# Two transformer blocks with several attentions, convolution and product-key expert mixture

A Trainium2 kernel in raw Bass, and a series of changes to it. Each change is traced through the code, then its result is given.

The kernel runs 256 tokens as two tiles of 128 through two transformer blocks and a final normalisation, with the residual stream kept in `X`. The sync engine streams weights through a ring of five slots, the tensor engine fills PSUM banks, and the scalar and vector engines empty them under the per-bank semaphores `filled` and `emptied`. Each normalisation of `X` is shared: the scalar engine puts sums of squares and roots into one column per norm and token tile, and the vector engine computes `var` and `rstd`, ordered by `sumsq_done`, `var_done` and `root_done`. The last stage runs 16 groups, one per token tile and head: the vector engine picks 16 experts by product keys, GPSIMD gathers their rows, the scalar engine builds diagonal weights, and the tensor engine sums the mix. Counting semaphores such as `experts_ready`, `u_in`, `u_free`, `mixw_done` and `diag_done` order these groups.

## The inputs

The reference program's inputs, by name, type and shape:

~~~text
x: float32 [1, 256, 1024]
norm_mix: float32 [1, 1024]
w_in: float32 [1, 1024, 4808]
w_up_a: float32 [1, 512, 1024]
w_up_b: float32 [1, 512, 1024]
w_out: float32 [1, 1024, 1024]
norm_ffn: float32 [1, 1024]
w_gate: float32 [1, 1024, 2816]
w_up: float32 [1, 1024, 2816]
w_down: float32 [1, 2816, 1024]
norm_final: float32 [1024]
norm1_g_2: float32 [1024]
w_in_2: float32 [1024, 1792]
q_norm_g_2: float32 [64]
k_norm_g_2: float32 [64]
conv_dw_2: float32 [31, 1, 512]
conv_b_2: float32 [512]
conv_ln_g_2: float32 [512]
conv_ln_b_2: float32 [512]
w_out_2: float32 [1024, 1024]
norm2_g_2: float32 [1024]
peer_wq_2: float32 [1024, 2048]
peer_keys_2: float32 [2, 128, 128]
peer_u_2: float32 [16384, 1024]
peer_v_2: float32 [16384, 1024]
final_g_2: float32 [1024]
~~~

## The kernel

This version passes the check below. Parts that the changes do not touch are left out, as marked.

~~~python
from contextlib import ExitStack
import numpy as np
import concourse.bass as bass
from concourse import mybir
F32 = mybir.dt.float32
U32 = mybir.dt.uint32
ALU = mybir.AluOpType
ACT = mybir.ActivationFunctionType
AX_X = mybir.AxisListType.X
P = 128
T = 256
TT = T // P
D = 1024
KD = D // P
HD = 64
NH = 8
FF = 2816
KF = FF // P
TOPK = 64
TAPS = 31
PAD = (TAPS - 1) // 2
NKEY = 128
NEXP = NKEY * NKEY
ETOP = 16
NGATE = 2 * KD
CC = 4
EPS = 1e-6
NNORM = 6
TURNED = (0, 1, 3, 4)
SCALE = HD ** -0.5
IDX_SCALE = (HD ** -0.5) * (NH ** -0.5)
MASKED = -1e30
TAKEN = -3e38
SLOT = 4096
RING = 5
WEIGHTS = (["qi", "qb", "qa", "ka", "va", "ga0", "ga1", "gb0", "gb1", "upa", "upb", "wo0", "wo1"]
           + [f"ff{j}" for j in range(KF // 2)] + [f"dn{j}" for j in range(6)]
           + ["q2", "ca", "cg", "wp0", "wp1"] + [f"wq{j}" for j in range(4)])
NSLOT = len(WEIGHTS)
SMALL = 3 * HD + NH
C_ID, C_COS, C_SIN, C_ACOS, C_ASIN = 0, 128, 256, 384, 512
C_MEAN, C_IOTA, C_LOGC, C_CAUSAL = 640, 768, 784, 784 + 512
NCONST = 784 + 1024
G_NORM, G_QK, G_TAP, G_CONV, G_KEYS = 0, 32, 160, 160 + CC * TAPS, 160 + CC * TAPS + 3 * CC
NPARAM = G_KEYS + 2 * NKEY
def constants():
    c = np.zeros((P, NCONST), np.float32)
    c[:, C_ID:C_ID + P] = np.eye(P)
    half = HD // 2
    freq = (np.float32(10000.0) ** (-np.arange(half, dtype=np.float32) / np.float32(half))).astype(np.float32)
    quarter = HD // 4
    afreq = (np.float32(10000.0) ** (-np.arange(quarter, dtype=np.float32) / np.float32(quarter))).astype(np.float32)
    for t in range(TT):
        pos = np.arange(t * P, (t + 1) * P)
        ang = pos.astype(np.float32)[:, None] * freq
        c[:, C_COS + t * HD:C_COS + (t + 1) * HD] = np.concatenate([np.cos(ang)] * 2, 1)
        c[:, C_SIN + t * HD:C_SIN + (t + 1) * HD] = np.concatenate([-np.sin(ang), np.sin(ang)], 1)
        row, col = (pos // 64).astype(np.float32)[:, None] * afreq, (pos % 64).astype(np.float32)[:, None] * afreq
        c[:, C_ACOS + t * HD:C_ACOS + (t + 1) * HD] = np.concatenate(
            [np.cos(row)] * 2 + [np.cos(col)] * 2, 1)
        c[:, C_ASIN + t * HD:C_ASIN + (t + 1) * HD] = np.concatenate(
            [-np.sin(row), np.sin(row), -np.sin(col), np.sin(col)], 1)
        q, k = pos[:, None], np.arange(T)[None, :]
        dist = q - k
        count = ((dist >= 0) & (dist <= P)).astype(np.int64)
        for dilation in (4, 16):
            count += (dist >= 0) & (dist % dilation == 0)
        c[:, C_LOGC + t * T:C_LOGC + (t + 1) * T] = np.where(count > 0, np.log(np.maximum(count, 1)), MASKED)
        c[:, C_CAUSAL + t * T:C_CAUSAL + (t + 1) * T] = np.where(dist >= 0, 0.0, MASKED)
    c[:, C_MEAN:C_MEAN + P] = 1.0 / (CC * P)
    c[:, C_IOTA:C_IOTA + 16] = np.arange(16)
    return c
class Psum:
    POOLS = {"D": (0, 1, 2), "S": (3, 4), "T": (5, 6)}
    def __init__(self, banks, filled, emptied):
        self.banks, self.filled, self.emptied = banks, filled, emptied
        self.at, self.order, self.uses, self.turn = {}, [], [0] * 8, dict.fromkeys(self.POOLS, 0)
        self.started = 0
    def plan(self, pool, name, bank=None):
        if bank is None:
            bank = self.POOLS[pool][self.turn[pool] % len(self.POOLS[pool])]
            self.turn[pool] += 1
        self.at[name] = (bank, self.uses[bank])
        self.order.append(name)
        self.uses[bank] += 1
    def bank(self, name):
        return self.banks[self.at[name][0]]
    def start(self, pe, name, freed=None):
        assert self.order[self.started] == name, (self.order[self.started], name)
        self.started += 1
        b, n = self.at[name]
        if freed:
            pe.wait_ge(*freed)
        elif n:
            pe.wait_ge(self.emptied[b], n)
        return self.banks[b]
    def fill(self, ins, name):
        ins.then_inc(self.filled[self.at[name][0]], 1)
    def full(self, eng, name):
        b, n = self.at[name]
        eng.wait_ge(self.filled[b], n + 1)
        return self.banks[b]
    def empty(self, ins, name):
        ins.then_inc(self.emptied[self.at[name][0]], 1)
    def copied(self, eng, name):
        b, n = self.at[name]
        eng.wait_ge(self.emptied[b], n + 1)
def units(kind):
    return [(kind, t, j) for t in range(TT) for j in range(NH // 2)]
def pair_of(j):
    h = 4 * (j // 2) + j % 2
    return (h, h + 2)
IDX_UNITS = [(0, (0, 2, 4, 6)), (0, (1, 3, 5, 7))] + [(1, pair_of(j)) for j in range(NH // 2)]
def nkeys(kind, t):
    return TT if kind == "G" else t + 1
def plan_psum(ps):
    def norm(i):
        for t in range(TT):
            for half in range(2):
                ps.plan("ST"[half], ("norm", i, t, half))
# ... lines 121 to 180 left out
    ps.plan("D", ("mean",))
    ps.plan("D", ("var",))
    for t in range(TT):
        for half in range(2):
            ps.plan("D", ("out2", t, half))
    norm(3)
    for h in range(NH):
        ps.plan("D", ("query", h))
        if h:
            ps.plan("S", ("match", h - 1))
    ps.plan("S", ("match", NH - 1))
    for t in range(TT):
        for half in range(2):
            ps.plan(None, ("mix", t, half), bank=(0, 1, 2, 5)[t * 2 + half])
def kernel_body(nc, x_in, stream, w_small, consts_in, params_in, norm_final, norm2_g, final_g,
                           peer_u, peer_v, out):
    with ExitStack() as ctx:
        def sb(name, shape, dt=F32):
            return ctx.enter_context(nc.sbuf_tensor(name, shape, dt))
        def sem(name):
            return ctx.enter_context(nc.semaphore(name))
        arena = sb("arena", [P, 32 * D])
        weight = [arena[:, r * SLOT:(r + 1) * SLOT] for r in range(RING)]
        gates = arena[:, RING * SLOT:RING * SLOT + NGATE * T].rearrange("p (c t) -> p c t", t=T)
# ... lines 205 to 225 left out
        X = sb("residual", [P, TT, D])
# ... lines 227 to 232 left out
        params = sb("params", [P, NPARAM])
        gain2 = sb("gain2", [P, D])
        tmp = gain2[:, :].rearrange("p (b n) -> p b n", b=2)
        work = sb("work", [P, 7168])
        S_sb = work[:, 0:1024].rearrange("p (b n) -> p b n", b=2)
        E_sb = work[:, 1024:2048].rearrange("p (b n) -> p b n", b=2)
        PT = work[:, 2048:3072].rearrange("p (b n) -> p b n", b=2)
        relu = work[:, 3072:4096].rearrange("p (b n) -> p b n", b=2)
        score = work[:, 4096:4608].rearrange("p (t n) -> p t n", t=TT)
        selected = work[:, 4608:5120].rearrange("p (t n) -> p t n", t=TT)
        small_w = work[:, 5120:5120 + KD * SMALL].rearrange("p (k n) -> p k n", k=KD)
        assert KD * SMALL <= 2048
        match = work[:, 0:4096].rearrange("p (g n) -> p g n", g=TT * NH)
        diag = work[:, 4096:6144].rearrange("p (i n) -> p i n", i=ETOP)
        query = work[:, 6144:7168].rearrange("p (b w t) -> p b w t", b=2, w=2)
        y_tok = work[:, 5120:5120 + NH * HD]
        sumsq = sb("sumsq", [P, 2 * NNORM])
        var = sb("var", [P, 2 * NNORM])
        root = sb("root", [P, 2 * NNORM])
        rstd = sb("rstd", [P, 2 * NNORM])
        flag = sb("flag", [P, 1])
        wi = sb("wi", [P, TT, NH])
        top8 = sb("top8", [P, 8])
        negmax = sb("negmax", [P, 3, TT, NH])
        den = sb("den", [P, 3, TT, NH])
        rden = sb("rden", [P, 3, TT, NH])
        head_ss = sb("head_ss", [P, 2, NH])
        head_var = sb("head_var", [P, 2, NH])
        head_root = sb("head_root", [P, 2, NH])
        head_rstd = sb("head_rstd", [P, 2, NH])
        turn_tab = sb("turn_tab", [P, TT, 4, HD])
        s_work = gain2[:, 0:4 * NKEY].rearrange("p (s w n) -> p s w n", s=2, w=2)
        s_top = sb("s_top", [P, 2, ETOP])
        s_idx = sb("s_idx", [P, 2, ETOP], U32)
        cand = gain2[:, 4 * NKEY:4 * NKEY + 512].rearrange("p (s n) -> p s n", s=2)
        c_top = sb("c_top", [P, 2, ETOP])
        c_pos = sb("c_pos", [P, ETOP], U32)
# ... lines 270 to 284 left out
        def table(at, t, n=HD):
            return consts[:, at + t * n:at + (t + 1) * n]
        filled = [sem(f"filled_bank{b}") for b in range(7)]
        emptied = [sem(f"emptied_bank{b}") for b in range(7)]
        banks = [ctx.enter_context(nc.psum_tensor(f"bank{b}", [P, 512], F32)) for b in range(8)]
        y_bank = banks[7]
        ps = Psum(banks, filled, emptied)
        plan_psum(ps)
        weight_in = [sem(f"weight_in{r}") for r in range(RING)]
        x_in_done = [sem(f"x_in{t}") for t in range(TT)]
        consts_done = sem("consts_in")
        small_done = sem("small_in")
        gain2_done = sem("gain2_in")
        norm_final_done = sem("norm_final_in")
        final_done = sem("final_gain_in")
        sumsq_done = sem("sumsq_done")
        var_done = sem("var_done")
        residual_done = sem("residual_done")
        merged_done = sem("merged_done")
        root_done = sem("root_done")
        normed = sem("normed")
        rotated_done = sem("rotated_done")
        relu_used = sem("relu_used")
# ... lines 308 to 338 left out
        def weight_ready(eng, name):
            n = WEIGHTS.index(name)
            eng.wait_ge(weight_in[n % RING], 16 * (n // RING + 1))
            return weight[n % RING]
        block = ctx.enter_context(nc.Block())
        @block.sync
        def _(sp):
            for t in range(TT):
                sp.dma_start(X[:, t, :], x_in[t * P:(t + 1) * P, :]).then_inc(x_in_done[t], 16)
            sp.dma_start(consts[:, :], consts_in).then_inc(consts_done, 16)
            sp.dma_start(params[:, :], params_in).then_inc(consts_done, 16)
            last = {"qi": ("qi", 1), "qb": ("qb", 1), "qa": ("qa", 1), "ka": ("ka", 1), "va": ("va", 1),
                    "ga0": ("gate", 1), "ga1": ("gate", 3), "gb0": ("gate", 5), "gb1": ("gate", 7),
                    "upa": ("up", KD - 1), "upb": ("up", KD - 1), "wo0": ("out", 1, 0), "wo1": ("out", 1, 1),
                    "dn5": ("kv2", 1), "q2": ("q2", 1), "ca": ("conv", CC - 1), "cg": ("conv", CC - 1),
                    "wp0": ("out2", 1, 0), "wp1": ("out2", 1, 1)}
            for n, name in enumerate(WEIGHTS):
                if n >= RING:
                    before = WEIGHTS[n - RING]
                    if before in last:
                        ps.full(sp, last[before])
                    elif before.startswith("ff"):
                        ps.full(sp, ("ffu", int(before[2:])))
                    else:
                        sp.wait_ge(down_read, int(before[2:]) + 1)
                sp.dma_start(weight[n % RING], stream[n]).then_inc(weight_in[n % RING], 16)
                if name == "qi":
                    sp.dma_start(small_w, w_small).then_inc(small_done, 16)
                if name == "dn0":
                    sp.wait_ge(merged_done, KD)
                    sp.dma_start(gain2[:, :], norm_final).then_inc(norm_final_done, 16)
                if name == "wq0":
                    ps.full(sp, ("out2", 0, 0))
                    sp.dma_start(gain2[:, :], norm2_g).then_inc(gain2_done, 16)
                    sp.dma_start(final_gain, final_g).then_inc(final_done, 16)
            for t in range(TT):
                sp.wait_ge(fout_done, t + 1)
                sp.dma_start(out[t * P:(t + 1) * P, :], X[:, t, :]).then_inc(out_done, 16)
            sp.wait_ge(out_done, 16 * TT)
        @block.tensor
        def _(pe):
            mm = nc.tensor.matmul
            def normed_turn(i):
                for t in range(TT):
                    pe.wait_ge(normed, TT * i + t + 1)
                    for half in range(2):
                        name = ("norm", i, t, half)
# ... lines 386 to 393 left out
            def tokens(block_name, t, w, n):
                bank = ps.start(pe, (block_name, t))
                for k in range(KD):
                    ins = mm(bank[:, 0:n], hT[:, k, t * P:(t + 1) * P], w[:, k, 0:n], start=k == 0, stop=k == KD - 1)
                ps.fill(ins, (block_name, t))
            def cols(name, n=512):
                return weight_ready(pe, name)[:, 0:KD * n].rearrange("p (k n) -> p k n", n=n)
            def turn(source, name, n):
                bank = ps.start(pe, name)
                for c in range(n):
                    ins = nc.tensor.transpose(bank[:, c * P:(c + 1) * P], source(c), ident)
                ps.fill(ins, name)
            def turn_queries(name, b, count):
                for t in range(TT):
                    pe.wait_ge(rotated_done, count + t)
                    turn(lambda c: rotated[:, b, t, c * P:(c + 1) * P], ("turn", name, t), 4)
# ... lines 410 to 427 left out
            def index_unit(n):
                t, heads = IDX_UNITS[n]
                nk = (t + 1) * P
                bank = ps.start(pe, ("index", n))
                for i, h in enumerate(heads):
                    rows = slice(HD * (h % 2), HD * (h % 2) + HD)
                    ins = mm(bank[:, i * nk:(i + 1) * nk], qT["qi"][rows, h // 2, t * P:(t + 1) * P],
                             kT[rows, 0, 0:nk], start=True, stop=True)
                ps.fill(ins, ("index", n))
# ... lines 437 to 451 left out
            def gate_fill(f):
                w = weight_ready(pe, ("ga0", "ga1", "gb0", "gb1")[f // 2])
                w = w.rearrange("p (k n) -> p k n", k=KD)
                bank = ps.start(pe, ("gate", f))
                for c in range(2):
                    at = ((2 * f + c) % 4) * P
                    for k in range(KD):
                        ins = mm(bank[:, c * T:(c + 1) * T], w[:, k, at:at + P], hT[:, k, :], start=k == 0, stop=k == KD - 1)
                ps.fill(ins, ("gate", f))
# ... lines 461 to 493 left out
            def turn_y(kind, index, t):
                pe.wait_ge(y_emptied, 2 * index + t + 1)
                turn(lambda c: y_tok[:, c * P:(c + 1) * P], ("y", kind, t), 4)
# ... lines 497 to 517 left out
            def project(name, w0, w1, source):
                w = [weight_ready(pe, n).rearrange("p (k n) -> p k n", k=KD) for n in (w0, w1)]
                for t in range(TT):
                    for half in range(2):
                        bank = ps.start(pe, (name, t, half))
                        for k in range(KD):
                            ins = mm(bank[:, :], source[:, k, t * P:(t + 1) * P], w[half][:, k, :],
                                     start=k == 0, stop=k == KD - 1)
                        ps.fill(ins, (name, t, half))
            pe.wait_ge(merged_done, KD)
            project("out", "wo0", "wo1", merged)
            normed_turn(1)
# ... lines 530 to 613 left out
            for t in range(TT):
# ... lines 615 to 617 left out
                with pe.Fori(t * NH, (t + 1) * NH, 1) as g:
                    for b in range(4):
                        pe.wait_ge(v_in[b], (g + 1) * 64)
                        pe.wait_ge(diag_done, g * 4 + (b + 1))
                        for i in range(4 * b, 4 * b + 4):
                            for half in range(2):
# ... lines 624 to 627 left out
        def _(act):
            activation = nc.scalar.activation
            steps = [0]
            def settle(ins):
                steps[0] += 1
                ins.then_inc(act_step, 1)
                act.wait_ge(act_step, steps[0])
            def norm_sums(i):
                for t in range(TT):
                    if i == 0:
                        act.wait_ge(x_in_done[t], 16)
                    else:
                        act.wait_ge(residual_done, TT * (i - 1) + t + 1)
                    activation(hT[:, 4 * t:4 * t + 4, :].rearrange("p c t -> p (c t)"), X[:, t, :], ACT.Square,
                               accum_out=sumsq[:, TT * i + t:TT * i + t + 1]).then_inc(sumsq_done, 1)
                    act.wait_ge(var_done, TT * i + t + 1)
                    activation(root[:, TT * i + t:TT * i + t + 1], var[:, TT * i + t:TT * i + t + 1],
                               ACT.Sqrt).then_inc(root_done, 1)
            def copy_turned(name, out_ap):
                bank = ps.full(act, name)
                ps.empty(activation(out_ap, bank[:, :].rearrange("p (c t) -> p c t", c=4), ACT.Copy), name)
            def index_relu(n):
                bank = ps.full(act, ("index", n))
                if n >= 2:
                    act.wait_ge(relu_used, n - 1)
                ps.empty(activation(relu[:, n % 2, :], bank[:, :], ACT.Relu), ("index", n))
# ... lines 654 to 704 left out
            ps.copied(act, ("gate", 5))
            for half in range(2):
                part = gates.rearrange("p (g c) t -> p g (c t)", g=2)[:, :, half * 4 * T:(half + 1) * 4 * T]
                activation(part, part, ACT.Sigmoid).then_inc(gate_done, 1)
            norm_sums(1)
            for j in range(KF // 2):
                bank = ps.full(act, ("ffg", j))
                ps.empty(activation(ff[:, 2 * j:2 * j + 2, :], bank[:, :].rearrange("p (c t) -> p c t", c=2), ACT.Silu), ("ffg", j))
            norm_sums(2)
            norm_sums(3)
            for n in range(2 * TT):
                t = n % TT
                name, cols = (("kv2", t), 2 * HD) if n < TT else (("q2", t), NH * HD)
                bank = ps.full(act, name)
                if n >= 2:
                    act.wait_ge(head_var_done, n - 1)
                activation(relu[:, n % 2, 0:cols], bank[:, 0:cols], ACT.Square).then_inc(head_sq_done, 1)
                act.wait_ge(head_var_done, n + 1)
                nh = cols // HD
                activation(head_root[:, n % 2, 0:nh], head_var[:, n % 2, 0:nh], ACT.Sqrt).then_inc(head_root_done, 1)
            for c in range(CC):
                bank = ps.full(act, ("conv", c))
                activation(conv_b[:, c, :], bank[:, T:2 * T], ACT.Sigmoid).then_inc(conv_sig, 1)
            name = ("turn", "k2")
            ps.empty(activation(kT[:, :, :].rearrange("p w t -> p (w t)"), ps.full(act, name)[:, :], ACT.Copy), name)
            for t in range(TT):
                copy_turned(("turn", "q2", t), qT["q2"][:, :, t * P:(t + 1) * P])
            attention("G", 2, 0, 0)
            act.wait_ge(center_done, 1)
            activation(conv_b[:, :, :], conv_a[:, :, :], ACT.Square).then_inc(square_done, 1)
            act.wait_ge(lvar_done, 1)
            activation(rstd_c[:, 1, :], rstd_c[:, 0, :], ACT.Sqrt).then_inc(lroot_done, 1)
            act.wait_ge(lnorm_done, 1)
            for c in range(CC):
                ins = activation(yT[:, 4 + c, :], conv_a[:, c, :], ACT.Silu,
                                 bias=params[:, G_CONV + 2 * CC + c:G_CONV + 2 * CC + c + 1],
                                 scale=params[:, G_CONV + CC + c:G_CONV + CC + c + 1])
            ins.then_inc(conv_out, 1)
            norm_sums(4)
            def copy_query(h):
                bank = ps.full(act, ("query", h))
                if h >= 2:
                    ps.full(act, ("match", h - 2))
                ps.empty(activation(query[:, h % 2, :, :], bank[:, :].rearrange("p (w t) -> p w t", w=2), ACT.Copy), ("query", h))
            def copy_match(h):
                bank = ps.full(act, ("match", h))
                out_ap = match.rearrange("p (t h) n -> p t h n", t=TT)[:, :, h, :]
                activation(out_ap, bank[:, :].rearrange("p (t n) -> p t n", t=TT), ACT.Copy)\
                    .then_inc(match_done, 1 if h < NH - 1 else 1 + NH)
            for h in range(NH):
                copy_query(h)
# ... lines 756 to 758 left out
            with act.Fori(0, TT * NH, 2) as g0:
                for b in range(2):
                    g = g0 + b
                    act.wait_ge(experts_ready, g + 1)
                    activation(c_exp[:, b, :], c_top[:, b, :], ACT.Exp, bias=c_neg[:, b, :],
                               accum_out=c_sum[:, b, :]).then_inc(cexp_done, 1)
                    act.wait_ge(u_free, g * 4 + 8)
                    activation(gelu[:, :], dots[:, :], ACT.Gelu_apprx_tanh).then_inc(gelu_done, 1)
                    act.wait_ge(mixw_done, g + 1)
                    for batch in range(4):
                        act.wait_ge(v_free, g * 4 + batch + 1)
                        for i in range(4 * batch, 4 * batch + 4):
                            ins = activation(diag[:, i, :], ident, ACT.Copy, scale=mixw[:, i:i + 1])
                        ins.then_inc(diag_done, 1)
            norm_sums(5)
        @block.vector
        def _(dve):
            v = nc.vector
            steps = [0]
            loop_step = dve.alloc_register("dve_loop_step")
            in_loop = [False]
            def settle(ins):
                steps[0] += 1
                ins.then_inc(dve_step, 1)
                if in_loop[0]:
                    dve.wait_ge(dve_step, loop_step)
                    dve.reg_add(loop_step, loop_step, 1)
                else:
                    dve.wait_ge(dve_step, steps[0])
            def column(buf, n):
                return buf[:, n:n + 1]
            def row(ap, n, width):
                return ap.unsqueeze(1).broadcast_to([P, n, width])
            def each(ap, n, width):
                return ap.unsqueeze(2).broadcast_to([P, n, width])
            def norm_scale(i, t):
                n = TT * i + t
                dve.wait_ge(sumsq_done, n + 1)
                v.tensor_scalar(column(var, n), column(sumsq, n), 1.0 / D, EPS, ALU.mult, ALU.add).then_inc(var_done, 1)
                dve.wait_ge(root_done, n + 1)
                settle(v.reciprocal(column(rstd, n), column(root, n)))
            def norm(i):
                for t in range(TT):
                    norm_scale(TURNED[i], t)
                    v.tensor_scalar(xs[:, t, :], X[:, t, :], column(rstd, TT * TURNED[i] + t), None,
                                    ALU.mult).then_inc(normed, 1)
                dve.wait_ge(normed, TT * (i + 1))
                for t in range(TT):
                    for half in range(2):
                        name = ("norm", i, t, half)
                        bank = ps.full(dve, name)
                        at = G_NORM + 8 * i + 4 * half
                        ps.empty(v.tensor_tensor(hT[:, 4 * half:4 * half + 4, t * P:(t + 1) * P],
                                                 bank[:, :].rearrange("p (c t) -> p c t", c=4),
                                                 each(params[:, at:at + 4], 4, P), ALU.mult), name)
            def residual(i, name):
                for t in range(TT):
                    for half in range(2):
                        bank = ps.full(dve, (name, t, half))
                        part = X[:, t, half * 512:(half + 1) * 512]
                        ps.empty(v.tensor_tensor(part, part, bank[:, :], ALU.add), (name, t, half))
                    ps.copied(dve, (name, t, 0))
                    ps.copied(dve, (name, t, 1))
                    v.memset(flag[:, :], 0.0).then_inc(residual_done, 1)
                    dve.wait_ge(residual_done, TT * i + t + 1)
            def rope(source, heads, t, out_ap, last):
                n = heads * HD
                a, b = tmp[:, 0, 0:n], tmp[:, 1, 0:n]
                halves = lambda ap: ap.rearrange("p (h w) -> p h w", h=2)
                settle(v.tensor_tensor(a.rearrange("p (h w) -> p h w", w=HD), source.rearrange("p (h w) -> p h w", w=HD),
                                       row(table(C_COS, t), heads, HD), ALU.mult))
                swapped = source.rearrange("p (h s w) -> p h s w", s=2, w=HD // 2)[:, :, ::-1, :]
                sine = table(C_SIN, t).rearrange("p (s w) -> p s w", s=2).unsqueeze(1).broadcast_to([P, heads, 2, HD // 2])
                settle_or = v.tensor_tensor(b.rearrange("p (h s w) -> p h s w", s=2, w=HD // 2), swapped, sine, ALU.mult)
                if last is not None:
                    ps.empty(settle_or, last)
                    ps.copied(dve, last)
                else:
                    settle(settle_or)
                if out_ap.shape == (P, n):
                    return v.tensor_tensor(out_ap, a, b, ALU.add)
                return v.tensor_tensor(out_ap, row(a, 2, n), row(b, 2, n), ALU.add)
            def rope_queries(name, b, before):
                for t in range(TT):
                    bank = ps.full(dve, (name, t))
                    if before is not None:
                        ps.full(dve, before(t))
                    rope(bank[:, :], NH, t, rotated[:, b, t, :], (name, t)).then_inc(rotated_done, 1)
                    rotated_count[0] += 1
                    dve.wait_ge(rotated_done, rotated_count[0])
# ... lines 849 to 895 left out
            def select_round(t):
                nk = (t + 1) * P
                settle(v.max(top8[:, :], score[:, t, 0:nk]))
                settle(v.match_replace(score[:, t, 0:nk], top8[:, :], score[:, t, 0:nk], TAKEN))
            def select_mask(t):
                nk = (t + 1) * P
                settle(v.tensor_scalar(selected[:, t, 0:nk], score[:, t, 0:nk], TAKEN / 2, MASKED, ALU.is_gt, ALU.mult))
                settle(v.tensor_tensor(selected[:, t, 0:nk], selected[:, t, 0:nk], table(C_CAUSAL, t, T)[:, 0:nk], ALU.add))
# ... lines 904 to 919 left out
            def attention(kind, index, bias):
                todo = units(kind)
                for s in range(len(todo)):
# ... lines 923 to 927 left out
                    if kind == "G":
                        settle(v.tensor_reduce(pair, bank[:, 0:2 * nk].rearrange("p (h n) -> p h n", h=2), AX_X, ALU.max))
                        v.tensor_scalar(pair, pair, -SCALE, None, ALU.mult).then_inc(max_done, 1)
                    else:
                        scaled = S_sb[:, s % 2, 0:2 * nk].rearrange("p (h n) -> p h n", h=2)
# ... lines 933 to 953 left out
            def normalise(kind, index, t):
                dve.wait_ge(exp_done, 8 * index + 4 * t + 4)
                settle(v.reciprocal(rden[:, index, t, :], den[:, index, t, :]))
                dve.wait_ge(pv_done, 8 * index + 4 * t + 4)
                if index or t:
                    before = ("y", kind, 0) if t else ("y", "ABG"[index - 1], 1)
                    ps.full(dve, before)
                v.tensor_tensor(y_tok[:, :].rearrange("p (h n) -> p h n", h=NH), y_bank[:, :].rearrange("p (h n) -> p h n", h=NH),
                                each(rden[:, index, t, :], NH, HD), ALU.mult).then_inc(y_emptied, 1)
            attention("A", 0, lambda t: table(C_LOGC, t, T))
            attention("B", 1, lambda t: selected[:, t, :])
            for c in range(KD):
                bank = ps.full(dve, ("up", c))
                dve.wait_ge(gate_done, c // 4 + 1)
                t2 = tmp[:, c % 2, :].rearrange("p (g t) -> p g t", g=2)
                ps.empty(v.tensor_tensor(t2, bank[:, :].rearrange("p (g t) -> p g t", g=2),
                                         gates.rearrange("p (g c) t -> p g c t", g=2)[:, :, c, :], ALU.mult), ("up", c))
                ps.copied(dve, ("up", c))
                v.tensor_tensor(merged[:, c, :], t2[:, 0, :], t2[:, 1, :], ALU.add).then_inc(merged_done, 1)
                dve.wait_ge(merged_done, c + 1)
            residual(0, "out")
            norm(1)
            for j in range(KF // 2):
                bank = ps.full(dve, ("ffu", j))
                ps.copied(dve, ("ffg", j))
                part = ff[:, 2 * j:2 * j + 2, :]
                ps.empty(v.tensor_tensor(part, part, bank[:, :].rearrange("p (c t) -> p c t", c=2), ALU.mult), ("ffu", j))
            residual(1, "down")
            dve.wait_ge(norm_final_done, 16)
            for t in range(TT):
                norm_scale(2, t)
                v.scalar_tensor_tensor(X[:, t, :], X[:, t, :], column(rstd, TT * 2 + t), gain2[:, :], ALU.mult,
                                       ALU.mult).then_inc(residual_done, 1)
                dve.wait_ge(residual_done, TT * 2 + t + 1)
            norm(2)
            def head_norm(n, bank, heads):
                b = n % 2
                dve.wait_ge(head_sq_done, n + 1)
                settle(v.tensor_reduce(head_ss[:, b, 0:heads], relu[:, b, 0:heads * HD].rearrange("p (h w) -> p h w", w=HD), AX_X, ALU.add))
                v.tensor_scalar(head_var[:, b, 0:heads], head_ss[:, b, 0:heads], 1.0 / HD, EPS, ALU.mult, ALU.add).then_inc(head_var_done, 1)
                dve.wait_ge(head_root_done, n + 1)
                settle(v.reciprocal(head_rstd[:, b, 0:heads], head_root[:, b, 0:heads]))
                ins = v.tensor_tensor(tmp[:, 0, 0:heads * HD].rearrange("p (h w) -> p h w", w=HD),
                                      bank[:, 0:heads * HD].rearrange("p (h w) -> p h w", w=HD),
                                      each(head_rstd[:, b, 0:heads], heads, HD), ALU.mult)
                return ins
# ... lines 1000 to 1044 left out
            bank = ps.full(dve, ("mean",))
            ps.empty(v.tensor_tensor(conv_a[:, :, :], conv_a[:, :, :], row(bank[:, 0:T], CC, T), ALU.subtract), ("mean",))
            ps.copied(dve, ("mean",))
            v.memset(flag[:, :], 0.0).then_inc(center_done, 1)
            bank = ps.full(dve, ("var",))
            ps.empty(v.tensor_scalar(rstd_c[:, 0, :], bank[:, 0:T], EPS, None, ALU.add), ("var",))
            ps.copied(dve, ("var",))
            v.memset(flag[:, :], 0.0).then_inc(lvar_done, 1)
            dve.wait_ge(lroot_done, 1)
            settle(v.reciprocal(rstd_c[:, 0, :], rstd_c[:, 1, :]))
            v.tensor_tensor(conv_a[:, :, :], conv_a[:, :, :], row(rstd_c[:, 0, :], CC, T), ALU.mult).then_inc(lnorm_done, 1)
            residual(3, "out2")
            norm(3)
            dve.wait_ge(gain2_done, 16)
            for t in range(TT):
                ins = v.tensor_tensor(hn[:, t, :], xs[:, t, :], gain2[:, :], ALU.mult)
            ins.then_inc(u_free, 4)
            dve.wait_ge(u_free, 4)
            def best(values, top, left):
                settle(v.max(top[:, 0:8], values))
                settle(v.match_replace(left, top[:, 0:8], values, TAKEN))
                settle(v.max(top[:, 8:16], left))
            def find(values, left, top, index):
                settle(v.max_index(index[:, 0:8], top[:, 0:8], values))
                settle(v.max_index(index[:, 8:16], top[:, 8:16], left))
            def choose(g, b):
                dve.wait_ge(match_done, g + 1)
                both = match.rearrange("p g n -> p (g n)")[:, bass.ds(g * 2 * NKEY, 2 * NKEY)]
                settle(v.tensor_copy(s_work[:, 0, :, :].rearrange("p w n -> p (w n)"), both))
                for w in range(2):
                    best(s_work[:, 0, w, :], s_top[:, w, :], s_work[:, 1, w, :])
                    find(s_work[:, 0, w, :], s_work[:, 1, w, :], s_top[:, w, :], s_idx[:, w, :])
                square = lambda ap: ap.rearrange("p (a b) -> p a b", a=ETOP)
                settle(v.tensor_tensor(square(cand[:, 0, :]), each(s_top[:, 0, :], ETOP, ETOP), row(s_top[:, 1, :], ETOP, ETOP), ALU.add))
                best(cand[:, 0, :], c_top[:, b, :], cand[:, 1, :])
                find(cand[:, 0, :], cand[:, 1, :], c_top[:, b, :], c_pos[:, :])
                settle(v.tensor_scalar(c_digit[:, 0, :], c_pos[:, :], 4, None, ALU.logical_shift_right))
                settle(v.tensor_scalar(c_digit[:, 1, :], c_pos[:, :], 15, None, ALU.bitwise_and))
                for w in range(2):
                    hot = square(cand[:, 0, :])
                    settle(v.tensor_tensor(hot, each(c_digit[:, w, :], ETOP, ETOP), row(iota, ETOP, ETOP), ALU.is_equal))
                    settle(v.tensor_tensor(hot, hot, row(s_idx[:, w, :], ETOP, ETOP), ALU.mult))
                    settle(v.tensor_reduce(c_part[:, w, :], hot, AX_X, ALU.add))
                settle(v.tensor_scalar(c_neg[:, b, :], c_top[:, b, 0:1], -1.0, None, ALU.mult))
                v.scalar_tensor_tensor(expert[:, b, :], c_part[:, 0, :], float(NKEY), c_part[:, 1, :], ALU.mult,
                                       ALU.add).then_inc(experts_ready, 1)
                dve.wait_ge(experts_ready, g + 1)
            def group(g, b, t, more):
                for batch in range(4):
                    dve.wait_ge(u_in[batch], (g + 1) * 64)
                    for i in range(4 * batch, 4 * batch + 4):
                        ins = v.tensor_tensor_reduce(out=u_rows[i], in0=u_rows[i], in1=hn[:, t, :], scale=1.0, scalar=0.0,
                                                     op0=ALU.mult, op1=ALU.add, accum_out=dots[:, i:i + 1])
                    ins.then_inc(u_free, 1)
                dve.wait_ge(cexp_done, g + 1)
                settle(v.reciprocal(c_rs[:, b, :], c_sum[:, b, :]))
                dve.wait_ge(gelu_done, g + 1)
                dve.wait_ge(diag_done, g * 4)
                v.scalar_tensor_tensor(mixw[:, :], c_exp[:, b, :], c_rs[:, b, :], gelu[:, :], ALU.mult,
                                       ALU.mult).then_inc(mixw_done, 1)
                if more:
                    for batch in range(4):
                        dve.wait_ge(v_in[batch], g * 64)
                    choose(g + 1, 1 - b)
            choose(0, 0)
            for t in range(TT):
                dve.reg_mov(loop_step, steps[0] + 1)
                in_loop[0], before = True, steps[0]
                first, end = t * NH, (t + 1) * NH - 2 * t
                with dve.Fori(first, end, 2) as g0:
                    for b in range(2):
                        group(g0 + b, b, t, True)
                in_loop[0] = False
                steps[0] = before + (steps[0] - before) * (end - first) // 2
            group(TT * NH - 2, 0, 1, True)
            group(TT * NH - 1, 1, 1, False)
            dve.wait_ge(final_done, 16)
            for t in range(TT):
                dve.wait_ge(v_free, 4 + 4 * NH * (t + 1))
                for half in range(2):
                    settle(v.tensor_copy(X[:, t, half * 512:(half + 1) * 512], ps.bank(("mix", t, half))[:, :]))
                v.memset(flag[:, :], 0.0).then_inc(residual_done, 1)
                norm_scale(5, t)
                v.scalar_tensor_tensor(X[:, t, :], X[:, t, :], column(rstd, TT * 5 + t), final_gain, ALU.mult,
                                       ALU.mult).then_inc(fout_done, 1)
        @block.gpsimd
        def _(pool):
            group_count = pool.alloc_register("group_count")
            u_count = pool.alloc_register("u_count")
            v_count = pool.alloc_register("v_count")
            for reg in (group_count, u_count, v_count):
                pool.reg_mov(reg, 1)
            with pool.Fori(0, TT * NH, 2) as g0:
                for b in range(2):
                    pool.wait_ge(experts_ready, group_count)
                    pool.reg_add(group_count, group_count, 1)
                    for table_in, rows, free, count, arrived in ((peer_u, u_rows, u_free, u_count, u_in),
                                                                 (peer_v, v_rows, v_free, v_count, v_in)):
                        for batch in range(4):
                            pool.wait_ge(free, count)
                            pool.reg_add(count, count, 1)
                            for i in range(4 * batch, 4 * batch + 4):
                                nc.gpsimd.indirect_dma_start(
                                    rows[i], None, table_in,
                                    bass.IndirectOffsetOnAxis(ap=expert[:, b, i:i + 1], axis=0)).then_inc(arrived[batch], 16)
def _blocks(w, n):
    k = w.shape[0] // P
    return [w[:, i:i + n].reshape(k, P, n).transpose(1, 0, 2).reshape(P, k * n) for i in range(0, w.shape[1], n)]
def kernel(**inputs):
# ... lines 1154 to 1170 left out
    for j in range(5):
        slots[f"dn{j}"] = down[4 * j:4 * j + 4].transpose(1, 0, 2).reshape(P, SLOT)
    slots["dn5"] = np.concatenate([down[20:22].transpose(1, 0, 2).reshape(P, 2 * D), _blocks(w_in2[:, 512:768], T)[0]], 1)
    slots["q2"], slots["ca"], slots["cg"] = (_blocks(w_in2[:, c:c + 512], 512)[0] for c in (0, 768, 1280))
    stream = np.stack([slots[n] for n in WEIGHTS])
    small = _blocks(np.concatenate([kb, vb, ki, wi], 1), SMALL)[0]
    cols = lambda x: x.reshape(-1, P).T
    params = np.concatenate(
        [cols(a["norm_mix"]), cols(a["norm_ffn"]), cols(a["norm1_g_2"]), cols(a["norm2_g_2"]),
         np.broadcast_to(a["q_norm_g_2"], (P, HD)), np.broadcast_to(a["k_norm_g_2"], (P, HD)),
         a["conv_dw_2"][:, 0, :].T.reshape(CC, P, TAPS).transpose(1, 0, 2).reshape(P, CC * TAPS),
         cols(a["conv_b_2"]), cols(a["conv_ln_g_2"]), cols(a["conv_ln_b_2"]),
         a["peer_keys_2"].transpose(2, 0, 1).reshape(P, 2 * NKEY)], 1)
    arrays = {"x_in": a["x"].reshape(T, D), "stream": stream, "w_small": small, "consts_in": constants(), "params_in": params,
              "norm_final": np.broadcast_to(a["norm_final"], (P, D)),
              "norm2_g": np.broadcast_to(a["norm2_g_2"], (P, D)), "final_g": np.broadcast_to(a["final_g_2"], (P, D)),
              "peer_u": a["peer_u_2"], "peer_v": a["peer_v_2"]}
    nc = _bacc.Bacc("TRN2", target_bir_lowering=False, num_devices=1)
    args, sent = [], {}
    for name, x in arrays.items():
        sent[f"{name}_dram"] = np.ascontiguousarray(x)
        args.append(nc.dram_tensor(f"{name}_dram", x.shape, mybir.dt.from_np(x.dtype), kind="ExternalInput").ap())
    args.append(nc.dram_tensor("out_dram", (T, D), F32, kind="ExternalOutput").ap())
    kernel_body(nc, *args)
    r = _run(nc, [sent], core_ids=[0])
    return r.results[0]["out_dram"].reshape(1, T, D)
~~~

## The check

Each version is built for the chip and then run in the instruction-level simulator with its race detector on. The run must end, and the outputs must be finite and agree with the reference within bounds. A version can fail by a data race (a PSUM bank conflict among them), a semaphore race, a deadlock, NaN or inf, wrong values, a read of memory that it has not written, or a refusal by the build. The simulator fills memory that was never written with NaN and refuses most reads of bytes that still belong to an earlier tile.

## Change 1, to the kernel above

~~~diff
--- before.py
+++ after.py
@@ -770,7 +770,12 @@
                         for i in range(4 * batch, 4 * batch + 4):
                             ins = activation(diag[:, i, :], ident, ACT.Copy, scale=mixw[:, i:i + 1])
                         ins.then_inc(diag_done, 1)
-            norm_sums(5)
+            for t in range(TT):
+                n = 8 + t
+                act.wait_ge(residual_done, TT * 3 + t + 1)
+                activation(xs[:, t, :], X[:, t, :], ACT.Square, accum_out=sumsq[:, n:n + 1]).then_inc(sumsq_done, 1)
+                act.wait_ge(var_done, n + 1)
+                activation(root[:, n:n + 1], var[:, n:n + 1], ACT.Sqrt).then_inc(root_done, 1)
         @block.vector
         def _(dve):
             v = nc.vector
~~~

The last `norm_sums(5)` on the scalar engine is written out as a loop that uses columns `8 + t`, waits for `residual_done` at `TT * 3 + t + 1`, and puts its squares in `xs`. Two things are to be checked: whether that `residual_done` count is reached only after the mix is in `X[:, t, :]`, and whether columns `8 + t` are those that `norm_scale(5, t)` uses.

`residual_done` reaches 1 and 2 in `residual(0, "out")`, 3 and 4 in `residual(1, "down")`, 5 and 6 in the `norm_final` scaling, and 7 and 8 in `residual(3, "out2")`. The mix is copied into `X[:, t, :]` only at the end, and the memsets after those copies make 9 and 10. The new loop waits for `TT * 3 + t + 1`, which is 7 and 8, so it does not wait for the mix. Its `var_done` counts of 9 and 10 were reached in `norm(3)`, so they do not hold it either.

The sums of squares go to columns 8 and 9, which `norm_sums(4)` had filled for `norm_scale(4, t)`. They raise `sumsq_done` from 10 to 11 and 12. `norm_scale(5, 0)` has `n` = 10, finds its count of 11, and reads `column(sumsq, n)`. Only `norm_sums(5)` wrote columns 10 and 11.

The early wait is a second fault, since the squares may read `X` while the mix is copied into it, but their sums and roots go only to columns 8 and 9, which the vector engine no longer reads. The vector engine meets the column that was never written.

Verdict: it reads memory that it has not written, or goes out of bounds.

Result: the version read memory that it had not written, or went out of bounds.

~~~text
RuntimeError: Attempt to read data for sbuf tensor sumsq (id: 15) accessed memory that's uninitialized
~~~

## Change 2, to the kernel above

This one passes the check and is taken as given; a later change starts from it.

~~~diff
--- before.py
+++ after.py
@@ -829,12 +829,12 @@
                                        row(table(C_COS, t), heads, HD), ALU.mult))
                 swapped = source.rearrange("p (h s w) -> p h s w", s=2, w=HD // 2)[:, :, ::-1, :]
                 sine = table(C_SIN, t).rearrange("p (s w) -> p s w", s=2).unsqueeze(1).broadcast_to([P, heads, 2, HD // 2])
-                settle_or = v.tensor_tensor(b.rearrange("p (h s w) -> p h s w", s=2, w=HD // 2), swapped, sine, ALU.mult)
+                ins = v.tensor_tensor(b.rearrange("p (h s w) -> p h s w", s=2, w=HD // 2), swapped, sine, ALU.mult)
                 if last is not None:
-                    ps.empty(settle_or, last)
+                    ps.empty(ins, last)
                     ps.copied(dve, last)
                 else:
-                    settle(settle_or)
+                    settle(ins)
                 if out_ap.shape == (P, n):
                     return v.tensor_tensor(out_ap, a, b, ALU.add)
                 return v.tensor_tensor(out_ap, row(a, 2, n), row(b, 2, n), ALU.add)
~~~

## Change 3, to the kernel above

~~~diff
--- before.py
+++ after.py
@@ -1053,7 +1053,7 @@
             dve.wait_ge(lroot_done, 1)
             settle(v.reciprocal(rstd_c[:, 0, :], rstd_c[:, 1, :]))
             v.tensor_tensor(conv_a[:, :, :], conv_a[:, :, :], row(rstd_c[:, 0, :], CC, T), ALU.mult).then_inc(lnorm_done, 1)
-            residual(3, "out2")
+            residual(2, "out2")
             norm(3)
             dve.wait_ge(gain2_done, 16)
             for t in range(TT):
@@ -1068,7 +1068,7 @@
                 settle(v.max_index(index[:, 0:8], top[:, 0:8], values))
                 settle(v.max_index(index[:, 8:16], top[:, 8:16], left))
             def choose(g, b):
-                dve.wait_ge(match_done, g + 1)
+                dve.wait_ge(match_done, g + 1 if not isinstance(g, int) or g < NH else NH)
                 both = match.rearrange("p g n -> p (g n)")[:, bass.ds(g * 2 * NKEY, 2 * NKEY)]
                 settle(v.tensor_copy(s_work[:, 0, :, :].rearrange("p w n -> p (w n)"), both))
                 for w in range(2):
~~~

The vector engine's `residual` call for `"out2"` takes index 2 instead of 3, and `choose` caps its `match_done` wait at `NH` for integer `g` of `NH` or more. Two things are to be checked: whether the work after each `flag` memset stays ordered with `residual_done` awaited at `TT * 2 + t + 1`, and whether `match_done` at `NH` implies that every `copy_match` has finished.

Each memset by which `residual` raises `residual_done` stands behind `ps.copied(dve, (name, t, 0))` and `ps.copied(dve, (name, t, 1))`, so both adds into `X[:, t, :]` are complete first. Six increments precede the call, and its own make 7 and 8, the counts that `norm_sums(4)` awaits. With index 2 the vector engine's own waits are for 5 and 6, already met, so they neither block nor hold anything. No printed line reads `flag`. Two awaited adds lie between the two memsets, on a queue that the Trainium skill's PSUM page calls strict FIFO. `norm_scale(4, t)` needs `sumsq_done` at 9 + t, which the scalar engine gives only after `residual_done` at 7 + t.

`choose` gets integers only for groups 0 and 15, and only the latter's wait changes, from 16 to 8. `copy_match` adds one for each of heads 0 to 6 and nine for head 7. Without head 7 the count stops at 7, so 8 means that the last copy on the scalar engine's FIFO queue is complete. Moreover, `choose` for group 14 has already waited for 15 on this engine.

Verdict: it passes the check.

Result: the version passed the check.

## Change 4, on top of change 3

~~~diff
--- before.py
+++ after.py
@@ -25,8 +25,6 @@
 NGATE = 2 * KD
 CC = 4
 EPS = 1e-6
-NNORM = 6
-TURNED = (0, 1, 3, 4)
 SCALE = HD ** -0.5
 IDX_SCALE = (HD ** -0.5) * (NH ** -0.5)
 MASKED = -1e30
@@ -192,7 +190,7 @@
     for t in range(TT):
         for half in range(2):
             ps.plan(None, ("mix", t, half), bank=(0, 1, 2, 5)[t * 2 + half])
-def kernel_body(nc, x_in, stream, w_small, consts_in, params_in, norm_final, norm2_g, final_g,
+def kernel_body(nc, x_in, stream, w_small, consts_in, params_in, norm2_g, final_g,
                            peer_u, peer_v, out):
     with ExitStack() as ctx:
         def sb(name, shape, dt=F32):
@@ -246,10 +244,10 @@
         diag = work[:, 4096:6144].rearrange("p (i n) -> p i n", i=ETOP)
         query = work[:, 6144:7168].rearrange("p (b w t) -> p b w t", b=2, w=2)
         y_tok = work[:, 5120:5120 + NH * HD]
-        sumsq = sb("sumsq", [P, 2 * NNORM])
-        var = sb("var", [P, 2 * NNORM])
-        root = sb("root", [P, 2 * NNORM])
-        rstd = sb("rstd", [P, 2 * NNORM])
+        sumsq = sb("sumsq", [P, 10])
+        var = sb("var", [P, 10])
+        root = sb("root", [P, 10])
+        rstd = sb("rstd", [P, 10])
         flag = sb("flag", [P, 1])
         wi = sb("wi", [P, TT, NH])
         top8 = sb("top8", [P, 8])
@@ -295,7 +293,6 @@
         consts_done = sem("consts_in")
         small_done = sem("small_in")
         gain2_done = sem("gain2_in")
-        norm_final_done = sem("norm_final_in")
         final_done = sem("final_gain_in")
         sumsq_done = sem("sumsq_done")
         var_done = sem("var_done")
@@ -364,9 +361,6 @@
                 sp.dma_start(weight[n % RING], stream[n]).then_inc(weight_in[n % RING], 16)
                 if name == "qi":
                     sp.dma_start(small_w, w_small).then_inc(small_done, 16)
-                if name == "dn0":
-                    sp.wait_ge(merged_done, KD)
-                    sp.dma_start(gain2[:, :], norm_final).then_inc(norm_final_done, 16)
                 if name == "wq0":
                     ps.full(sp, ("out2", 0, 0))
                     sp.dma_start(gain2[:, :], norm2_g).then_inc(gain2_done, 16)
@@ -711,7 +705,6 @@
                 bank = ps.full(act, ("ffg", j))
                 ps.empty(activation(ff[:, 2 * j:2 * j + 2, :], bank[:, :].rearrange("p (c t) -> p c t", c=2), ACT.Silu), ("ffg", j))
             norm_sums(2)
-            norm_sums(3)
             for n in range(2 * TT):
                 t = n % TT
                 name, cols = (("kv2", t), 2 * HD) if n < TT else (("q2", t), NH * HD)
@@ -740,7 +733,7 @@
                                  bias=params[:, G_CONV + 2 * CC + c:G_CONV + 2 * CC + c + 1],
                                  scale=params[:, G_CONV + CC + c:G_CONV + CC + c + 1])
             ins.then_inc(conv_out, 1)
-            norm_sums(4)
+            norm_sums(3)
             def copy_query(h):
                 bank = ps.full(act, ("query", h))
                 if h >= 2:
@@ -770,7 +763,12 @@
                         for i in range(4 * batch, 4 * batch + 4):
                             ins = activation(diag[:, i, :], ident, ACT.Copy, scale=mixw[:, i:i + 1])
                         ins.then_inc(diag_done, 1)
-            norm_sums(5)
+            for t in range(TT):
+                n = 8 + t
+                act.wait_ge(residual_done, TT * 3 + t + 1)
+                activation(xs[:, t, :], X[:, t, :], ACT.Square, accum_out=sumsq[:, n:n + 1]).then_inc(sumsq_done, 1)
+                act.wait_ge(var_done, n + 1)
+                activation(root[:, n:n + 1], var[:, n:n + 1], ACT.Sqrt).then_inc(root_done, 1)
         @block.vector
         def _(dve):
             v = nc.vector
@@ -799,9 +797,8 @@
                 settle(v.reciprocal(column(rstd, n), column(root, n)))
             def norm(i):
                 for t in range(TT):
-                    norm_scale(TURNED[i], t)
-                    v.tensor_scalar(xs[:, t, :], X[:, t, :], column(rstd, TT * TURNED[i] + t), None,
-                                    ALU.mult).then_inc(normed, 1)
+                    norm_scale(i, t)
+                    v.tensor_scalar(xs[:, t, :], X[:, t, :], column(rstd, TT * i + t), None, ALU.mult).then_inc(normed, 1)
                 dve.wait_ge(normed, TT * (i + 1))
                 for t in range(TT):
                     for half in range(2):
@@ -979,12 +976,6 @@
                 part = ff[:, 2 * j:2 * j + 2, :]
                 ps.empty(v.tensor_tensor(part, part, bank[:, :].rearrange("p (c t) -> p c t", c=2), ALU.mult), ("ffu", j))
             residual(1, "down")
-            dve.wait_ge(norm_final_done, 16)
-            for t in range(TT):
-                norm_scale(2, t)
-                v.scalar_tensor_tensor(X[:, t, :], X[:, t, :], column(rstd, TT * 2 + t), gain2[:, :], ALU.mult,
-                                       ALU.mult).then_inc(residual_done, 1)
-                dve.wait_ge(residual_done, TT * 2 + t + 1)
             norm(2)
             def head_norm(n, bank, heads):
                 b = n % 2
@@ -1068,7 +1059,7 @@
                 settle(v.max_index(index[:, 0:8], top[:, 0:8], values))
                 settle(v.max_index(index[:, 8:16], top[:, 8:16], left))
             def choose(g, b):
-                dve.wait_ge(match_done, g + 1 if not isinstance(g, int) or g < NH else NH)
+                dve.wait_ge(match_done, g + 1)
                 both = match.rearrange("p g n -> p (g n)")[:, bass.ds(g * 2 * NKEY, 2 * NKEY)]
                 settle(v.tensor_copy(s_work[:, 0, :, :].rearrange("p w n -> p (w n)"), both))
                 for w in range(2):
@@ -1124,8 +1115,8 @@
                 for half in range(2):
                     settle(v.tensor_copy(X[:, t, half * 512:(half + 1) * 512], ps.bank(("mix", t, half))[:, :]))
                 v.memset(flag[:, :], 0.0).then_inc(residual_done, 1)
-                norm_scale(5, t)
-                v.scalar_tensor_tensor(X[:, t, :], X[:, t, :], column(rstd, TT * 5 + t), final_gain, ALU.mult,
+                norm_scale(4, t)
+                v.scalar_tensor_tensor(X[:, t, :], X[:, t, :], column(rstd, 8 + t), final_gain, ALU.mult,
                                        ALU.mult).then_inc(fout_done, 1)
         @block.gpsimd
         def _(pool):
@@ -1182,7 +1173,6 @@
          cols(a["conv_b_2"]), cols(a["conv_ln_g_2"]), cols(a["conv_ln_b_2"]),
          a["peer_keys_2"].transpose(2, 0, 1).reshape(P, 2 * NKEY)], 1)
     arrays = {"x_in": a["x"].reshape(T, D), "stream": stream, "w_small": small, "consts_in": constants(), "params_in": params,
-              "norm_final": np.broadcast_to(a["norm_final"], (P, D)),
               "norm2_g": np.broadcast_to(a["norm2_g_2"], (P, D)), "final_g": np.broadcast_to(a["final_g_2"], (P, D)),
               "peer_u": a["peer_u_2"], "peer_v": a["peer_v_2"]}
     nc = _bacc.Bacc("TRN2", target_bir_lowering=False, num_devices=1)
~~~

The `norm_final` input, its DMA and its scaling of `X` are removed, the remaining norms are renumbered into ten columns, and `choose` waits for `match_done` at `g + 1` again. Two things are to be checked: whether the reference feeds `X` from `residual(1, "down")` to `norm(2)` without that scaling, and whether both engines' `residual_done` and `sumsq_done` counts and columns agree after the renumbering.

In the version it starts from, `residual(1, "down")` is followed by a `scalar_tensor_tensor` that multiplies `X` by `column(rstd, TT * 2 + t)` and by `gain2`, loaded from `a["norm_final"]`. That version passes, so the reference contains this normalisation. Here `X` reaches `norm(2)` unscaled, and `params` is not altered to carry the gain. The division in `norm(2)` makes up for the missing `rstd` there, apart from `EPS`, but not for a gain per column. `residual(2, "out2")` then adds its branch to the unscaled `X`, so the two parts of the sum are weighted differently for each token. `norm(3)` cannot separate them again, and `hn` takes the error into the experts.

The renumbering itself agrees. Three `residual` calls give `residual_done` 1 to 6, awaited by `norm_sums(1)` to `norm_sums(3)`, and the last memsets give the 7 and 8 of the new loop. `sumsq_done` is 8 before that loop, then 9 and 10, and both engines use columns `8 + t`. `match_done` ends at 7 + 9 = 16. Nothing blocks, and the kernel computes a different function.

Verdict: it gives wrong values.

Result: the version gave wrong values.

~~~text
output 0 (1, 256, 1024): relative error 1.584e-01 (under 2e-2 is asked for); farthest at (0, 0, 63): 4.786461353302002 for -6.254265785217285
~~~

## Change 5, on top of change 2

~~~diff
--- before.py
+++ after.py
@@ -1099,7 +1099,8 @@
                 dve.wait_ge(cexp_done, g + 1)
                 settle(v.reciprocal(c_rs[:, b, :], c_sum[:, b, :]))
                 dve.wait_ge(gelu_done, g + 1)
-                dve.wait_ge(diag_done, g * 4)
+                if not (isinstance(g, int) and g == 0):
+                    dve.wait_ge(diag_done, g * 4)
                 v.scalar_tensor_tensor(mixw[:, :], c_exp[:, b, :], c_rs[:, b, :], gelu[:, :], ALU.mult,
                                        ALU.mult).then_inc(mixw_done, 1)
                 if more:
@@ -1110,7 +1111,7 @@
             for t in range(TT):
                 dve.reg_mov(loop_step, steps[0] + 1)
                 in_loop[0], before = True, steps[0]
-                first, end = t * NH, (t + 1) * NH - 2 * t
+                first, end = ((2, NH), (NH, TT * NH - 2))[t]
                 with dve.Fori(first, end, 2) as g0:
                     for b in range(2):
                         group(g0 + b, b, t, True)
~~~

The `diag_done` wait in `group` is skipped for integer `g` of 0, and the two vector loops now cover groups 2 to `NH` and `NH` to `TT * NH - 2`, ends excluded. Two things are to be checked: whether the vector engine runs every group whose `u_in` and `experts_ready` counts the other engines expect, and whether `loop_step` and `steps` match `dve_step` under the new bounds.

`group` gets a loop value inside `dve.Fori` and the integers 14 and 15 after it, so the new condition removes no wait. The first loop starts at 2, and no other call runs groups 0 and 1, while the scalar engine and GPSIMD still count from 0. `choose(0, 0)` raises `experts_ready` to 1. GPSIMD passes its first wait and, with `u_free` at 4, issues its first group's u gathers: four per batch at 16 each, so `u_in[0]` reaches 64. Its second group waits for `experts_ready` at 2.

The vector engine enters `group` with `g` = 2 and waits for `u_in[0]` at (2 + 1) * 64 = 192. The second `experts_ready` comes from `choose(g + 1, 1 - b)` at the end of that same `group`. The scalar engine is held too, at `u_free` 8, since only `group` raises it above 4.

The step counts agree: both loops make three trips, and `(end - first) // 2` is 3. They do not matter, because the vector engine and GPSIMD each wait for the other and `fout_done` stays at 0.

Verdict: it deadlocks.

Result: the version deadlocked.

~~~text
DeadlockException: Deadlock detected!
simulate(): machine quiescent with 50 timeline(s) still parked — deadlock:
  core 0 I-136: parked on SemWait { wait: SyncWait { sync_type: semaphore, id: 169, ant_name: Some("fout_done"), wait_mode: sem_ge_imm, wait_value: Some(1), wait_reg: None }, receive_overhead_ns: 0 }
  core 0 I-1934: parked on DeviceAcquire { device: Engine { engine: PE, component: WAIT_STAGE }, role: OTHER, parts: DeviceParts { mask: 65535, mode: 0 } }
  core 0 I-1934: parked on SemWait { wait: SyncWait { sync_type: semaphore, id: 168, ant_name: Some("diag_done"), wait_mode: sem_ge_reg, wait_value: None, wait_reg: Some("PE_tmp_1931") }, receive_overhead_ns: 29 }
  core 0 I-1935: parked on DeviceAcquire { device: Engine { engine: PE, component: WAIT_STAGE }, role: OTHER, parts: DeviceParts { mask: 65535, mode: 0 } }
[cut]
~~~
